# Expert loop: token rows fetched two tiles ahead, and four of six weight chunks split ahead of each tile

A Trainium2 kernel in raw Bass, reviewed for correctness before it was run.

## The reference

~~~python
import math
import jax, jax.numpy as jnp
from jax import lax
import numpy as np
D_MODEL = 1024
BATCH = 1
SEQ = 1024
DEPTH = 1
MIX_WIDTH = D_MODEL
ATT_WIDTH = MIX_WIDTH // 2
SGU_WIDTH = MIX_WIDTH - ATT_WIDTH
DIFF_HEADS = 4
DIFF_HEAD_DIM = ATT_WIDTH // DIFF_HEADS // 2
DIFF_VALUE_DIM = 2 * DIFF_HEAD_DIM
ROPE_DIM = DIFF_HEAD_DIM // 4
ROPE_THETA = 500000.0
QBLOCK = 128
SGU_GROUPS = 4
SGU_GROUP_WIDTH = SGU_WIDTH // SGU_GROUPS
CHUNK = 128
Q_COLS = DIFF_HEADS * 2 * DIFF_HEAD_DIM
K_COLS = DIFF_HEADS * 2 * DIFF_HEAD_DIM
V_COLS = DIFF_HEADS * DIFF_VALUE_DIM
IN_COLS = Q_COLS + K_COLS + V_COLS + 2 * SGU_WIDTH
N_GROUPS = 4
EXPERTS_PER_GROUP = 8
N_EXPERTS = N_GROUPS * EXPERTS_PER_GROUP
TOP_K_IN_GROUP = 2
D_FF_EXPERT = D_MODEL // 2
RMS_EPS = 1e-6
NEG_INF = -1e30
kernel_name = "hymba_diffattn_sgu_hmoe_layer"
def rms_norm(x, g):
    xf = x.astype(jnp.float32)
    y = xf * lax.rsqrt(jnp.mean(xf * xf, axis=-1, keepdims=True) + RMS_EPS)
    return (y * g.astype(jnp.float32)).astype(x.dtype)
def layer_norm(x, g, b):
    xf = x.astype(jnp.float32)
    mu = jnp.mean(xf, axis=-1, keepdims=True)
    xc = xf - mu
    y = xc * lax.rsqrt(jnp.mean(xc * xc, axis=-1, keepdims=True) + RMS_EPS)
    return (y * g.astype(jnp.float32) + b.astype(jnp.float32)).astype(x.dtype)
def rope_tables(positions):
    inv_freq = ROPE_THETA ** (-jnp.arange(0, ROPE_DIM, 2, dtype=jnp.float32) / ROPE_DIM)
    ang = positions.astype(jnp.float32)[..., None] * inv_freq
    return jnp.cos(ang), jnp.sin(ang)
def apply_partial_rope(x, cos, sin):
    half = ROPE_DIM // 2
    c = cos[:, :, None, None, :]
    s = sin[:, :, None, None, :]
    x1 = x[..., :half].astype(jnp.float32)
    x2 = x[..., half:ROPE_DIM].astype(jnp.float32)
    r1 = (x1 * c - x2 * s).astype(x.dtype)
    r2 = (x1 * s + x2 * c).astype(x.dtype)
    return jnp.concatenate([r1, r2, x[..., ROPE_DIM:]], axis=-1)
def diff_attention(q, k, v, lam):
    B, S, H, _, d = q.shape
    nb = S // QBLOCK
    kt = k.transpose(0, 2, 3, 1, 4)
    vt = v.transpose(0, 2, 1, 3)
    qb = q.transpose(0, 2, 3, 1, 4).reshape(B, H, 2, nb, QBLOCK, d).transpose(3, 0, 1, 2, 4, 5)
    key_pos = jnp.arange(S)
    def block(args):
        q_blk, i = args
        s = jnp.einsum('bhmqd,bhmkd->bhmqk', q_blk, kt, preferred_element_type=jnp.float32)
        q_pos = i * QBLOCK + jnp.arange(QBLOCK)
        mask = key_pos[None, :] <= q_pos[:, None]
        s = jnp.where(mask, s, NEG_INF)
        p = jax.nn.softmax(s, axis=-1)
        a = p[:, :, 0] - lam * p[:, :, 1]
        return jnp.einsum('bhqk,bhkv->bhqv', a.astype(vt.dtype), vt)
    out = lax.map(block, (qb, jnp.arange(nb)))
    return out.transpose(1, 0, 3, 2, 4).reshape(B, S, H, DIFF_VALUE_DIM)
def spatial_gating(u, v, ln_g, ln_b, w_s, b_s):
    B, S, _ = v.shape
    nc = S // CHUNK
    vn = layer_norm(v, ln_g, ln_b)
    vc = vn.reshape(B, nc, CHUNK, SGU_GROUPS, SGU_GROUP_WIDTH)
    w = w_s * jnp.tril(jnp.ones((CHUNK, CHUNK), dtype=w_s.dtype))
    s = jnp.einsum('gts,bcsgd->bctgd', w, vc) + b_s.T[None, None, :, :, None]
    return u * s.reshape(B, S, SGU_WIDTH)
def hier_moe(h, wg, bg, we, be, w_gate, w_up, w_down):
    B, S, D = h.shape
    T = B * S
    xt = h.reshape(T, D)
    g_logits = (xt @ wg).astype(jnp.float32) + bg.astype(jnp.float32)
    g_probs = jax.nn.softmax(g_logits, axis=-1)
    p_grp, grp = lax.top_k(g_probs, 1)
    e_logits = ((xt @ we).astype(jnp.float32) + be.astype(jnp.float32)).reshape(T, N_GROUPS, EXPERTS_PER_GROUP)
    e_logits = jnp.take_along_axis(e_logits, grp[:, :, None], axis=1)[:, 0]
    top_logit, top_e = lax.top_k(e_logits, TOP_K_IN_GROUP)
    gates = p_grp * jax.nn.softmax(top_logit, axis=-1)
    flat_id = (grp * EXPERTS_PER_GROUP + top_e).reshape(-1)
    order = jnp.argsort(flat_id)
    tok = order // TOP_K_IN_GROUP
    xs = xt[tok]
    sizes = jnp.bincount(flat_id, length=N_EXPERTS).astype(jnp.int32)
    hg = lax.ragged_dot(xs, w_gate, sizes)
    hu = lax.ragged_dot(xs, w_up, sizes)
    ys = lax.ragged_dot(jax.nn.silu(hg) * hu, w_down, sizes)
    ys = ys * gates.reshape(-1)[order][:, None].astype(ys.dtype)
    out = jnp.zeros((T, D), dtype=ys.dtype).at[tok].add(ys)
    return out.reshape(B, S, D)
def setup_inputs(seed: int = 0) -> dict:
    key = jax.random.key(seed)
    ks = jax.random.split(key, 24)
    f32 = jnp.float32
    L = DEPTH
    def nrm(k, shape, scale):
        return jax.random.normal(k, shape, f32) * scale
    x = jax.random.normal(ks[0], (BATCH, SEQ, D_MODEL), f32)
    offset = jax.random.randint(ks[1], (BATCH, 1), 0, 4096, dtype=jnp.int32)
    positions = (offset + jnp.arange(SEQ, dtype=jnp.int32)[None, :]).astype(jnp.int32)
    return {
        "x": x,
        "positions": positions,
        "norm_mix_g": 1.0 + nrm(ks[2], (L, D_MODEL), 0.02),
        "w_in": nrm(ks[3], (L, D_MODEL, IN_COLS), D_MODEL ** -0.5),
        "q_norm_g": 1.0 + nrm(ks[4], (L, DIFF_HEAD_DIM), 0.02),
        "k_norm_g": 1.0 + nrm(ks[5], (L, DIFF_HEAD_DIM), 0.02),
        "lambda_q1": nrm(ks[6], (L, DIFF_HEAD_DIM), 0.1),
        "lambda_k1": nrm(ks[7], (L, DIFF_HEAD_DIM), 0.1),
        "lambda_q2": nrm(ks[8], (L, DIFF_HEAD_DIM), 0.1),
        "lambda_k2": nrm(ks[9], (L, DIFF_HEAD_DIM), 0.1),
        "diff_out_norm_g": 1.0 + nrm(ks[10], (L, DIFF_VALUE_DIM), 0.02),
        "sgu_ln_g": 1.0 + nrm(ks[11], (L, SGU_WIDTH), 0.02),
        "sgu_ln_b": nrm(ks[12], (L, SGU_WIDTH), 0.02),
        "sgu_w": nrm(ks[13], (L, SGU_GROUPS, CHUNK, CHUNK), 0.5 * CHUNK ** -0.5),
        "sgu_b": 1.0 + nrm(ks[14], (L, SGU_GROUPS, CHUNK), 0.01),
        "sgu_out_norm_g": 1.0 + nrm(ks[15], (L, SGU_GROUPS, SGU_GROUP_WIDTH), 0.02),
        "w_out": nrm(ks[16], (L, MIX_WIDTH, D_MODEL), MIX_WIDTH ** -0.5),
        "norm_ffn_g": 1.0 + nrm(ks[17], (L, D_MODEL), 0.02),
        "router_group_w": nrm(ks[18], (L, D_MODEL, N_GROUPS), D_MODEL ** -0.5),
        "router_group_b": nrm(ks[19], (L, N_GROUPS), 0.01),
        "router_expert_w": nrm(ks[20], (L, D_MODEL, N_EXPERTS), D_MODEL ** -0.5),
        "router_expert_b": nrm(ks[21], (L, N_EXPERTS), 0.01),
        "expert_w_gate": nrm(ks[22], (L, N_EXPERTS, D_MODEL, D_FF_EXPERT), D_MODEL ** -0.5),
        "expert_w_up": nrm(jax.random.fold_in(ks[22], 1), (L, N_EXPERTS, D_MODEL, D_FF_EXPERT), D_MODEL ** -0.5),
        "expert_w_down": nrm(ks[23], (L, N_EXPERTS, D_FF_EXPERT, D_MODEL), D_FF_EXPERT ** -0.5),
    }
def reference(x, positions, norm_mix_g, w_in, q_norm_g, k_norm_g, lambda_q1, lambda_k1,
              lambda_q2, lambda_k2, diff_out_norm_g, sgu_ln_g, sgu_ln_b, sgu_w, sgu_b,
              sgu_out_norm_g, w_out, norm_ffn_g, router_group_w, router_group_b,
              router_expert_w, router_expert_b, expert_w_gate, expert_w_up, expert_w_down):
    B, S, _ = x.shape
    cos, sin = rope_tables(positions)
    scale = DIFF_HEAD_DIM ** -0.5
    h = x
    for l in range(DEPTH):
        lambda_init = 0.8 - 0.6 * math.exp(-0.3 * l)
        hn = rms_norm(h, norm_mix_g[l])
        proj = hn @ w_in[l]
        q, k, v, su, sv = jnp.split(
            proj, [Q_COLS, Q_COLS + K_COLS, Q_COLS + K_COLS + V_COLS, Q_COLS + K_COLS + V_COLS + SGU_WIDTH], axis=-1)
        q = q.reshape(B, S, DIFF_HEADS, 2, DIFF_HEAD_DIM)
        k = k.reshape(B, S, DIFF_HEADS, 2, DIFF_HEAD_DIM)
        v = v.reshape(B, S, DIFF_HEADS, DIFF_VALUE_DIM)
        q = apply_partial_rope(rms_norm(q, q_norm_g[l]), cos, sin) * scale
        k = apply_partial_rope(rms_norm(k, k_norm_g[l]), cos, sin)
        lam = (jnp.exp(jnp.sum(lambda_q1[l].astype(jnp.float32) * lambda_k1[l].astype(jnp.float32)))
               - jnp.exp(jnp.sum(lambda_q2[l].astype(jnp.float32) * lambda_k2[l].astype(jnp.float32)))
               + lambda_init)
        att = diff_attention(q, k, v, lam)
        att = rms_norm(att, diff_out_norm_g[l]) * (1.0 - lambda_init)
        att = att.reshape(B, S, ATT_WIDTH)
        su = jax.nn.gelu(su, approximate=False)
        sv = jax.nn.gelu(sv, approximate=False)
        sg = spatial_gating(su, sv, sgu_ln_g[l], sgu_ln_b[l], sgu_w[l], sgu_b[l])
        sg = rms_norm(sg.reshape(B, S, SGU_GROUPS, SGU_GROUP_WIDTH), sgu_out_norm_g[l]).reshape(B, S, SGU_WIDTH)
        mix = jnp.concatenate([att, sg], axis=-1)
        h = h + mix @ w_out[l]
        hn = rms_norm(h, norm_ffn_g[l])
        h = h + hier_moe(hn, router_group_w[l], router_group_b[l], router_expert_w[l], router_expert_b[l],
                         expert_w_gate[l], expert_w_up[l], expert_w_down[l])
    return h
_drawn_inputs = setup_inputs
def setup_inputs(seed=0):
    import zlib
    import numpy as np
    out = dict(_drawn_inputs(seed))
    spreads = {}
    factors = {'q_norm_g': 3.97,
     'k_norm_g': 3.273,
     'lambda_q1': 3.238,
     'lambda_k2': 6.891,
     'diff_out_norm_g': 10.377,
     'sgu_ln_g': 113.301,
     'sgu_ln_b': 145.698,
     'sgu_b': 200.0,
     'sgu_out_norm_g': 9.292,
     'router_group_b': 25.046,
     'router_expert_b': 24.66,
     'norm_ffn_g': 5.072}
    for name, (base, spread) in spreads.items():
        noise = np.random.default_rng([zlib.crc32(name.encode()), seed]).standard_normal(out[name].shape)
        drawn = base * np.exp(spread * noise) if base else spread * noise
        out[name] = __import__('jax').numpy.asarray(drawn.astype(out[name].dtype))
    for name, factor in factors.items():
        out[name] = (out[name] * factor).astype(out[name].dtype)
    return out
~~~

## The kernel before

This version passed the check below.

Parts that the change does not touch are left out, as marked.

~~~python
from contextlib import ExitStack
import numpy as np
import concourse.bass as bass
from concourse import mybir
ALU = mybir.AluOpType
ACT = mybir.ActivationFunctionType
AX = mybir.AxisListType
F32 = mybir.dt.float32
F32R = mybir.dt.float32r
BF16 = mybir.dt.bfloat16
I32 = mybir.dt.int32
P = 128
BANK = 512
KB = 1024
D = 1024
SEQ = 1024
T = SEQ // P
KD = D // P
H = 4
DH = 64
QK = 2 * H
ROPE = DH // 4
HALF = ROPE // 2
THETA = 500000.0
G = 4
WB = 512
NB_IN, NB_OUT = 5, 2
EPS = 1e-6
LAMBDA_INIT = 0.2
NEG = -1e30
NG, EG = 4, 8
NE = NG * EG
F = 512
OVER = 2 * SEQ // P - 1
NT = NE + OVER + 1
NTHR = SEQ // P - 1
EMPTY = 1 << 20
SV, SU, Q, K, V = range(5)
COLUMN = {Q: 0, K: 1, V: 2, SU: 3, SV: 4}
STEPS_IN = NB_IN * KD
STEPS = STEPS_IN + NB_OUT * KD
CHUNKS = 6
AHEAD = 3
CHUNK = 3 * D * F // CHUNKS // P
RAW, RING = 8, 4
def build(nc, x, positions, norm_mix_g, w_in, q_norm_g, k_norm_g, lambda_q1, lambda_k1, lambda_q2,
          lambda_k2, diff_out_norm_g, sgu_ln_g, sgu_ln_b, sgu_w, sgu_b, sgu_out_norm_g, w_out,
          norm_ffn_g, router_group_w, router_group_b, router_expert_w, router_expert_b,
          expert_w_gate, expert_w_up, expert_w_down, out):
    ctx = ExitStack()
    with ctx:
        hn2_dram = nc.dram_tensor("hn2_rows", [SEQ, D], F32).ap()
        y_dram = nc.dram_tensor("expert_rows", [2 * SEQ, D], F32).ap()
        table_dram = nc.dram_tensor("slot_table", [P * NT, 2], I32).ap()
        base = -(-nc.sbuf_base // 64) * 64
        A = base + 31 * KB
        B = A + 64 * KB
        C = B + 80 * KB
        at_const = [base]
        def place(name, shape, dt, offset):
            return nc.alloc_sbuf_tensor_at(name, shape, dt, offset=offset)
        def const(name, shape, dt):
            size = int(np.prod(shape[1:])) * (2 if dt == BF16 else 4)
            t = place(name, shape, dt, at_const[0])
            at_const[0] += -(-size // 32) * 32
            assert at_const[0] <= A, name
            return t
        ident = const("ident", [P, P], F32)
        identb = const("identb", [P, P], BF16)
        causal = const("causal", [P, P], BF16)
        earlier = const("earlier", [P, P], BF16)
        onesb = const("onesb", [P, P], BF16)
        gmix = const("gmix", [P, D], F32)
        gffn = const("gffn", [P, D], F32)
        lng = const("lng", [P, WB], F32)
        lnb = const("lnb", [P, WB], F32)
        gsgu = const("gsgu", [P, WB], F32)
        gatt = const("gatt", [P, P], F32)
        gq = const("gq", [P, DH], F32)
        gk = const("gk", [P, DH], F32)
        lam4 = const("lam4", [P, 4, DH], F32)
        lam = const("lam", [P, 8], F32)
        wsT = const("wsT", [P, G, P], F32)
        bs = const("bs", [P, G], F32)
        router = const("router", [P, KD, NG + NE], F32)
        rbias = const("rbias", [P, NG + NE], F32)
        posi = const("posi", [P, T], I32)
        posf = const("posf", [P, T], F32)
        ang = const("ang", [P, 4, T, HALF], F32)
        cs = const("cs", [P, T, HALF], F32)
        sn = const("sn", [P, T, HALF], F32)
        ss = const("ss", [P, T], F32)
        rs = const("rs", [P, T], F32)
        ss2 = const("ss2", [P, T], F32)
        rs2 = const("rs2", [P, T], F32)
        stat = const("stat", [P, 6], F32)
        mv = const("mv", [P, T, 2], F32)
        lnr = const("lnr", [P, 2], F32)
        half = const("half", [P, QK], F32)
        sums = const("sums", [P, 2, QK], F32)
        inv = const("inv", [P, 2, QK], F32)
        sq = const("sq", [P, 2, WB], F32)
        rp = const("rp", [P, 4, QK, HALF], F32)
        nmax = const("nmax", [P, 2 * H * T], F32)
# ... lines 105 to 133 left out
        w_lo = place("w_lo", [P, RING, WB], F32R, C + 24 * KB)
        ew_raw = place("ew_raw", [P, CHUNKS, CHUNK], F32, B)
        ew_lo = place("ew_lo", [P, CHUNKS, CHUNK], F32R, B)
        ew_hi = place("ew_hi", [P, CHUNKS, CHUNK], F32R, B + CHUNKS * CHUNK * 4)
        xg = place("xg", [P, D], F32, C + 16 * KB)
        xT_hi = place("xT_hi", [P, KD, P], F32R, C + 20 * KB)
# ... lines 140 to 144 left out
        R = A + 38 * KB
# ... lines 146 to 162 left out
        thr = scratch("thr", [P, NTHR])
        ocol = scratch("ocol", [P, OVER + 1])
        eid = scratch("eid", [P, OVER + 1])
        total = scratch("total", [P, T + 1, NE])
        nover = scratch("nover", [P, NE])
# ... lines 168 to 184 left out
        cmpt = place("cmpt", [P, NE, NE], F32, A + 60 * KB)
        init = place("init", [P, 2 * NT], I32, W0 + 15 * KB)
        slots = place("slots", [P, NT, 2], I32, A + 56 * KB)
        eidi = place("eidi", [P, 2, OVER + 1], I32, A + 57 * KB)
        PS = [ctx.enter_context(nc.psum_tensor(f"ps{i}", [P, 2 * BANK], F32)) for i in range(4)]
        def bank(i):
            return PS[i // 2][:, BANK * (i % 2):BANK * (i % 2) + BANK]
        def sem(name):
            return ctx.enter_context(nc.semaphore(name))
# ... lines 194 to 219 left out
        eid_ready, rtab, init_ready, zeroed = sem("eid_ready"), sem("rtab"), sem("init_ready"), sem("zeroed")
        ew_in = [sem(f"ew_in{c}") for c in range(CHUNKS)]
        ew_hi_done, ew_lo_done = sem("ew_hi_done"), sem("ew_lo_done")
        rows_in, rows_turned, xT_hi_done, xT_lo_done = sem("rows_in"), sem("rows_turned"), sem("xT_hi_done"), sem("xT_lo_done")
        chunk_used, silu_done, hid_done, hid_turned, actT_hi_done, actT_lo_done = (
            sem(n) for n in ("chunk_used", "silu_done", "hid_done", "hid_turned", "actT_hi_done", "actT_lo_done"))
        ya_done, yb_done, y_out, idx_first, idx1_set, idx2_set, moe_done = (
            sem(n) for n in ("ya_done", "yb_done", "y_out", "idx_first", "idx1_set", "idx2_set", "moe_done"))
        yin_sem = [sem(f"yin{t}") for t in range(T)]
        h1_done, h2_done, out_done = sem("h1_done"), sem("h2_done"), sem("out_done")
# ... lines 230 to 245 left out
        SMALL = [(lng[:, :], sgu_ln_g.broadcast_to([P, WB])), (lnb[:, :], sgu_ln_b.broadcast_to([P, WB])),
# ... lines 247 to 263 left out
        def _(sp):
# ... lines 265 to 279 left out
            sp.wait_ge(w_used, STEPS)
            for c in range(CHUNKS):
                sp.dma_start(by_row(ew_raw, c), expert_chunk(0, c)).then_inc(ew_in[c], 16)
            with sp.Fori(0, NE - 1) as i:
                for c in range(CHUNKS):
                    sp.wait_ge(chunk_used, CHUNKS * i + c + 1)
                    sp.dma_start(by_row(ew_raw, c), expert_chunk(i + 1, c)).then_inc(ew_in[c], 16)
            sp.wait_ge(eid_ready, 2)
            with sp.Fori(0, OVER) as o:
                e = sp.value_load(eidi[0:1, 0, bass.ds(o, 1)], min_val=0, max_val=NE)
                with sp.If(e < NE):
                    weights = sp.value_load(eidi[0:1, 1, bass.ds(o, 1)], min_val=0, max_val=NE - 1)
                    for c in range(CHUNKS):
                        sp.wait_ge(chunk_used, CHUNKS * (NE - 1) + CHUNKS * o + c + 1)
                        sp.dma_start(by_row(ew_raw, c), expert_chunk(weights, c)).then_inc(ew_in[c], 16)
            sp.wait_ge(moe_done, 1)
# ... lines 296 to 302 left out
        def _(pool):
# ... lines 304 to 375 left out
                r = inv[:, n % 2, 0:vectors]
                pool.wait_ge(sums_done, n + 1)
                link(rstd(r, sums[:, n % 2, 0:vectors], width))
                link(pool.tensor_tensor(mt, mt, r.unsqueeze(2).broadcast_to([P, vectors, width]), ALU.mult))
                if m is su:
                    pool.tensor_tensor(su[:, t, :], su[:, t, :], gsgu[:, :], ALU.mult).then_inc(sg_done, 1)
                    continue
                gain = (gq if m is q else gk if m is k else gatt)[:, :].unsqueeze(1).broadcast_to([P, vectors, width])
                ins = pool.tensor_tensor(mt, mt, gain, ALU.mult)
                if m is att:
                    ins.then_inc(att_done, 1)
                else:
                    link(ins)
                    rotate(mt, t)
            for t in range(T):
                pool.wait_ge(ss2_ready, t + 1)
                rstd(rs2[:, t:t + 1], ss2[:, t:t + 1], D).then_inc(rs2_ready, 1)
            pool.wait_ge(w_used, STEPS)
            pool.memset(init[:, :], EMPTY).then_inc(init_ready, 1)
            pool.wait_ge(init_ready, 1)
            pool.dma_start(table_dram.rearrange("(p a) c -> p (a c)", p=P), init[:, :]).then_inc(table_init, 16)
            pool.iota(revg[:, :], pattern=[[-1, NG]], base=NG, channel_multiplier=0,
                      allow_small_or_imprecise_dtypes=True).then_inc(rtab, 1)
            pool.iota(reve[:, :], pattern=[[-1, NE]], base=NE, channel_multiplier=0,
                      allow_small_or_imprecise_dtypes=True).then_inc(rtab, 1)
            pool.iota(ecol[:, :], pattern=[[1, NE]], base=0, channel_multiplier=0,
                      allow_small_or_imprecise_dtypes=True).then_inc(rtab, 1)
            pool.iota(thr[:, :], pattern=[[P, NTHR]], base=P, channel_multiplier=0,
                      allow_small_or_imprecise_dtypes=True).then_inc(rtab, 1)
            pool.iota(ocol[:, :], pattern=[[1, OVER + 1]], base=0, channel_multiplier=0,
                      allow_small_or_imprecise_dtypes=True).then_inc(rtab, 1)
            pool.iota(pairs[:, :, :, 0], pattern=[[0, 2], [P, T]], base=0, channel_multiplier=1).then_inc(rtab, 1)
            pool.iota(pairs[:, :, :, 1], pattern=[[SEQ, 2], [P, T]], base=0, channel_multiplier=1).then_inc(rtab, 1)
            link(pool.memset(tri[:, :, :], 1.0))
            pool.affine_select(out=tri[:, :, :], in_=tri[:, :, :], compare_op=ALU.is_ge, fill=0.0, base=0,
                               pattern=[[1, NE], [-1, NE]], channel_multiplier=0).then_inc(rtab, 1)
            pool.memset(xg[:, :], 0.0).then_inc(zeroed, 1)
            pool.wait_ge(zeroed, 1)
            pool.wait_ge(table_init, 16)
            pool.wait_ge(slots_ready, 1)
            pool.wait_ge(rtab, 8)
            for c in range(2):
                for t in range(T):
                    pool.indirect_dma_start(
                        out=table_dram, out_offset=bass.IndirectOffsetOnAxis(ap=sloti[:, c, t:t + 1], axis=0),
                        in_=pairs[:, c, t, :], in_offset=None).then_inc(table_out, 16)
            pool.wait_ge(table_out, 16 * 2 * T)
            pool.dma_start(slots[:, :, :], table_dram.rearrange("(p a) c -> p a c", p=P)).then_inc(slots_in, 16)
            pool.wait_ge(slots_in, 16)
            last_token, last_row = pool.to_reg(SEQ - 1), pool.to_reg(2 * SEQ - 1)
            def fetch_rows(i, is_set, times):
                pool.tensor_copy(idx1[:, :], slots[:, bass.ds(i, 1), 0]).then_inc(is_set, 1)
                for b in range(2):
                    pool.wait_ge(hn2_out[b], 16 * T // 2)
                pool.wait_ge(is_set, times)
                pool.indirect_dma_start(
                    out=xg[:, :], out_offset=None, in_=hn2_dram,
                    in_offset=bass.IndirectOffsetOnAxis(ap=idx1[:, 0:1], axis=0),
                    bounds_check=last_token, oob_is_err=False).then_inc(rows_in, 16)
            def tile(i):
                tiles, loads = pool.snap(i + 1), pool.snap(16 * i + 16)
                pool.wait_ge(rows_turned, tiles)
                pool.wait_ge(rows_in, loads)
                pool.tensor_copy(idx2[:, :], slots[:, bass.ds(i, 1), 1]).then_inc(idx2_set, 1)
                fetch_rows(tiles, idx1_set, tiles)
                pool.wait_ge(slots_in, 16)
                pool.wait_ge(ya_done, tiles)
                pool.wait_ge(yb_done, tiles)
                pool.wait_ge(idx2_set, tiles)
                pool.indirect_dma_start(
                    out=y_dram, out_offset=bass.IndirectOffsetOnAxis(ap=idx2[:, 0:1], axis=0),
                    in_=y[:, :], in_offset=None,
                    bounds_check=last_row, oob_is_err=False).then_inc(y_out, 16)
                pool.wait_ge(y_out, loads)
            fetch_rows(0, idx_first, 1)
            with pool.Fori(0, NE) as i:
                tile(i)
            pool.wait_ge(eid_ready, 2)
            with pool.Fori(0, OVER) as o:
                e = pool.value_load(eidi[0:1, 0, bass.ds(o, 1)], min_val=0, max_val=NE)
                with pool.If(e < NE):
                    tile(o + NE)
            pool.memset(idx2[:, :], 0).then_inc(moe_done, 1)
        @block.scalar
        def _(act):
            def copy(dst, src):
                return nc.scalar.activation(dst, src, ACT.Copy)
            def square_x(t):
                act.wait_ge(x_in[t % 4], 16 * (t // 4 + 1))
                if t:
                    act.wait_ge(ss_ready, t)
                nc.scalar.activation(sq1[:, :], xin[:, t % 4, :], ACT.Square,
                                     accum_out=ss[:, t:t + 1]).then_inc(ss_ready, 1)
            def split_w(s):
                act.wait_ge(w_in_sem[s % RAW], 16 * (s // RAW + 1))
                if s >= RING:
                    act.wait_ge(w_used, s - RING + 1)
                copy(w_hi[:, s % RING, :], w_raw[:, s % RAW, :]).then_inc(w_hi_done, 1)
            square_x(0)
            for t in range(T):
                if t + 1 < T:
                    square_x(t + 1)
                act.wait_ge(x_turned, t + 1)
                copy(hn_hi[:, :, P * t:P * t + P], PS[t % 2][:, :].rearrange("p (k n) -> p k n", n=P))\
                    .then_inc(hn_hi_done, 1)
            for s in range(RING):
                split_w(s)
            act.wait_ge(rope_arg, 2)
            nc.scalar.activation(sn[:, :, :], ang[:, 2], ACT.Sin).then_inc(sin_done, 1)
            nc.scalar.activation(cs[:, :, :], ang[:, 3], ACT.Sin).then_inc(sin_done, 1)
            act.wait_ge(lam_dot, 1)
            nc.scalar.activation(lam[:, 2:4], lam[:, 0:2], ACT.Exp).then_inc(lam_exp, 1)
            def evacuate(j):
                for t in range(T):
                    if t < T - 1:
                        act.wait_ge(acc_ready, (T - 1) * j + t + 1)
                    else:
                        act.wait_ge(w_used, KD * (j + 1))
                    dst = {SV: sv, SU: su, Q: q, K: k, V: v}[j]
                    nc.scalar.activation(dst[:, t, :], bank(t), ACT.Gelu if j in (SV, SU) else ACT.Copy)\
                        .then_inc(acc_out, 1)
            for s in range(STEPS_IN):
                if s % KD == KD - 1:
                    evacuate(s // KD)
                split_w(s + RING)
            for t in range(T):
                act.wait_ge(qk_turned, 2 * t + 1)
                copy(qT[:, :, P * t:P * t + P], bank(6).rearrange("p (h n) -> p h n", n=P)).then_inc(qT_done, 1)
            def turned_out(u, groups):
                n = u // H + 1
                for g0 in range(0, n, 4):
                    w = min(4, n - g0)
                    act.wait_ge(a_turned, groups + 1)
                    if u >= 2:
                        act.wait_ge(o_ready, u - 1)
                    copy(probT[:, u % 2, g0:g0 + w, :], bank(6)[:, 0:P * w].rearrange("p (k n) -> p k n", n=P))\
                        .then_inc(aT_done, 1)
                    groups += 1
                return groups
            groups = 0
            for u in range(H * T):
                n = u // H + 1
                for m in range(2):
                    act.wait_ge(max_done, 2 * u + m + 1)
                    if u >= 2:
                        act.wait_ge(a_turned, done_groups(u - 2))
                    nc.scalar.activation(prob[:, u % 2, m, 0:P * n], PS[(2 * u + m) % 3][:, 0:P * n], ACT.Exp,
                                         bias=nmax[:, 2 * u + m:2 * u + m + 1],
                                         accum_out=lsum[:, u, m:m + 1]).then_inc(exp_done, 1)
                if u >= 1:
                    groups = turned_out(u - 1, groups)
            groups = turned_out(H * T - 1, groups)
            for t in range(T):
                act.wait_ge(mix_turned, t + 1)
                copy(mix_hi[:, :, P * t:P * t + P], PS[t % 2][:, :].rearrange("p (k n) -> p k n", n=P))\
                    .then_inc(mix_hi_done, 1)
            for s in range(STEPS_IN + RING, STEPS):
                split_w(s)
            for t in range(T):
                act.wait_ge(h_ready, T + t + 1)
                if t:
                    act.wait_ge(ss2_ready, t)
                nc.scalar.activation(sq2[:, :], h[:, t, :], ACT.Square,
                                     accum_out=ss2[:, t:t + 1]).then_inc(ss2_ready, 1)
            for t in range(T):
                act.wait_ge(hn2_ready, t + 1)
                act.dma_start(hn2_dram[P * t:P * t + P, :], hn2[:, t % 2, :]).then_inc(hn2_out[t % 2], 16)
                act.wait_ge(h_turned, t + 1)
                if t:
                    act.wait_ge(logits, t)
                copy(hnT2[:, :, :], PS[t % 2][:, :].rearrange("p (k n) -> p k n", n=P)).then_inc(hT_done, 1)
            act.wait_ge(gd_ready, 1)
            nc.scalar.activation(gexp[:, :, :], gd[:, :, :], ACT.Exp).then_inc(gexp_done, 1)
            act.wait_ge(dm_ready, 1)
            nc.scalar.activation(r8["e2"][:, :], r8["dm"][:, :], ACT.Exp).then_inc(e2_done, 1)
            def split_chunks(i, chunks):
                for c in chunks:
                    act.wait_ge(ew_in[c], 16 * i + 16)
                    copy(ew_hi[:, c, :], ew_raw[:, c, :]).then_inc(ew_hi_done, 1)
            def turn_rows(i):
                act.wait_ge(rows_turned, i + 1)
                copy(xT_hi[:, :, :], PS[1][:, :].rearrange("p (k n) -> p k n", n=P)).then_inc(xT_hi_done, 1)
            def tile(i, ahead):
                split_chunks(i, range(AHEAD, 4))
                act.wait_ge(chunk_used, CHUNKS * i + 2)
                nc.scalar.activation(gact[:, :], bank(0), ACT.Silu).then_inc(silu_done, 1)
                split_chunks(i, range(4, CHUNKS))
                act.wait_ge(hid_turned, i + 1)
                copy(actT_hi[:, :, :], bank(4).rearrange("p (k n) -> p k n", n=P)).then_inc(actT_hi_done, 1)
                turn_rows(i + 1)
                if ahead:
                    split_chunks(i + 1, range(AHEAD - 1))
                act.wait_ge(chunk_used, CHUNKS * i + CHUNKS)
                copy(y[:, 0:BANK], bank(6)).then_inc(ya_done, 1)
                if ahead:
                    split_chunks(i + 1, range(AHEAD - 1, AHEAD))
            act.wait_ge(w_used, STEPS)
            split_chunks(0, range(AHEAD))
            turn_rows(0)
            with act.Fori(0, NE - 1) as i:
                tile(i, True)
            tile(NE - 1, False)
            act.wait_ge(eid_ready, 2)
            with act.Fori(0, OVER) as o:
                e = act.value_load(eidi[0:1, 0, bass.ds(o, 1)], min_val=0, max_val=NE)
                with act.If(e < NE):
                    split_chunks(o + NE, range(AHEAD))
                    tile(o + NE, False)
        @block.vector
        def _(dve):
            steps = [0]
            def link(ins):
                steps[0] += 1
                ins.then_inc(dve_step, 1)
                dve.wait_ge(dve_step, steps[0])
            def residual(j):
                dve.wait_ge(hx_in, 16)
                for t in range(T):
                    if t < T - 1:
                        dve.wait_ge(acc_ready, (T - 1) * (NB_IN + j) + t + 1)
                    else:
                        dve.wait_ge(w_used, STEPS_IN + KD * (j + 1))
                    dst = h[:, t, WB * j:WB * j + WB]
                    dve.tensor_tensor(dst, bank(t), dst, ALU.add).then_inc(h_ready, 1)
            def take_logits(t):
                dve.wait_ge(logits, t + 1)
                dve.tensor_tensor(lg[:, t, :], bank(4 + t % 2)[:, 0:NG + NE], rbias[:, :], ALU.add).then_inc(lg_done, 1)
            dve.wait_ge(gmix_in, 16)
            def scale_x(t):
                dve.wait_ge(rs_ready, t + 1)
                if t >= 2:
                    dve.wait_ge(x_turned, t - 1)
                dve.scalar_tensor_tensor(out=xs[:, t % 2, :], in0=xin[:, t % 4, :], scalar=rs[:, t:t + 1],
                                         in1=gmix[:, :], op0=ALU.mult, op1=ALU.mult).then_inc(xs_ready, 1)
            def lower(dst, turned, hi, t):
                return dve.tensor_tensor(dst[:, :, P * t:P * t + P],
                                         turned.rearrange("p (k n) -> p k n", n=P),
                                         hi[:, :, P * t:P * t + P].bitcast(F32), ALU.subtract)
            scale_x(0)
            for t in range(T):
                if t + 1 < T:
                    scale_x(t + 1)
                dve.wait_ge(hn_hi_done, t + 1)
                lower(hn_lo, PS[t % 2][:, :], hn_hi, t).then_inc(hn_lo_done, 1)
            def split_w(s):
                dve.wait_ge(w_hi_done, s + 1)
                dve.tensor_tensor(w_lo[:, s % RING, :], w_raw[:, s % RAW, :], w_hi[:, s % RING, :].bitcast(F32),
                                  ALU.subtract).then_inc(w_lo_done, 1)
            for s in range(RING):
                split_w(s)
            dve.wait_ge(small_in, 16 * len(SMALL))
            link(dve.tensor_copy(posf[:, :], posi[:, :]))
            for i in range(HALF):
                link(dve.tensor_scalar(ang[:, 0, :, i], posf[:, :], float(np.float32(THETA ** (-2.0 * i / ROPE))), None,
                                       ALU.mult))
            a0, turns, a2, a3 = (ang[:, i] for i in range(4))
            ROUND = 1.5 * 2.0 ** 23
# ... lines 633 to 639 left out
            LIM = 3.1415925
# ... lines 641 to 768 left out
            for t in range(T):
                link(dve.tensor_tensor(total[:, t + 1, :], total[:, t, :],
                                       bank(7)[:, NE * t:NE * t + NE], ALU.add))
            link(dve.tensor_tensor(pos[:, :, :], bank(6)[:, 0:T * NE].rearrange("p (t e) -> p t e", e=NE),
                                   total[:, 0:T, :], ALU.add))
            link(dve.tensor_tensor(cmpt[:, :, 0:NTHR], total[:, T, :].unsqueeze(2).broadcast_to([P, NE, NTHR]),
                                   thr[:, :].unsqueeze(1).broadcast_to([P, NE, NTHR]), ALU.is_gt))
            link(dve.reduce_sum(nover[:, :], cmpt[:, :, 0:NTHR], AX.X))
            link(dve.tensor_tensor(cmpt[:, :, :], tri[:, :, :], nover[:, :].unsqueeze(1).broadcast_to([P, NE, NE]),
                                   ALU.mult))
            link(dve.reduce_sum(cum[:, :], cmpt[:, :, :], AX.X))
            link(dve.tensor_tensor(cmpt[:, 0:OVER + 1, :], cum[:, :].unsqueeze(1).broadcast_to([P, OVER + 1, NE]),
                                   ocol[:, :].unsqueeze(2).broadcast_to([P, OVER + 1, NE]), ALU.is_le))
            link(dve.reduce_sum(eid[:, :], cmpt[:, 0:OVER + 1, :], AX.X))
            link(dve.tensor_tensor(offs[:, :], cum[:, :], nover[:, :], ALU.subtract))
            link(dve.tensor_tensor(offs[:, :], offs[:, :], ecol[:, :], ALU.subtract))
            link(dve.tensor_scalar(offs[:, :], offs[:, :], float(NE - 1), None, ALU.add))
            link(dve.tensor_copy(posn[:, :, :], pos[:, :, :]))
            link(dve.tensor_scalar(qti[:, :, :], posn[:, :, :], 7, None, ALU.arith_shift_right))
            link(dve.tensor_copy(qt[:, :, :], qti[:, :, :]))
            link(dve.tensor_tensor(ev[:, :, :], qt[:, :, :], offs[:, :].unsqueeze(1).broadcast_to(es), ALU.add))
            link(dve.tensor_scalar(rk[:, :, :], qt[:, :, :], 0.0, None, ALU.is_gt))
            link(dve.tensor_tensor(ev[:, :, :], ev[:, :, :], rk[:, :, :], ALU.mult))
            link(dve.scalar_tensor_tensor(out=ev[:, :, :], in0=pos[:, :, :], scalar=float(NT), in1=ev[:, :, :],
                                          op0=ALU.mult, op1=ALU.add))
            link(dve.scalar_tensor_tensor(out=ev[:, :, :], in0=qt[:, :, :], scalar=float(-P * NT), in1=ev[:, :, :],
                                          op0=ALU.mult, op1=ALU.add))
            link(dve.tensor_tensor(ev[:, :, :], ev[:, :, :], ecol[:, :].unsqueeze(1).broadcast_to(es), ALU.add))
            for oh, s in ((oh1, "slot1"), (oh2, "slot2")):
                link(dve.tensor_tensor(rk[:, :, :], oh[:, :, :], ev[:, :, :], ALU.mult))
                link(dve.reduce_sum(R8[s], rk[:, :, :], AX.X))
            link(dve.tensor_copy(sloti[:, 0, :], R8["slot1"]))
            dve.tensor_copy(sloti[:, 1, :], R8["slot2"]).then_inc(slots_ready, 1)
            dve.tensor_copy(eidi[:, 0, :], eid[:, :]).then_inc(eid_ready, 1)
            dve.tensor_scalar(eidi[:, 1, :], eid[:, :], float(NE - 1), None, ALU.min).then_inc(eid_ready, 1)
            dve.wait_ge(gexp_done, 1)
            link(dve.reduce_sum(R8["gsum"], gexp[:, :, :], AX.X))
            dve.wait_ge(e2_done, 1)
            link(dve.tensor_scalar(R8["den"], R8["e2"], 1.0, None, ALU.add))
            link(dve.tensor_tensor(R8["den"], R8["den"], R8["gsum"], ALU.mult))
            link(dve.reciprocal(R8["gate1"], R8["den"]))
            link(dve.tensor_tensor(R8["gate2"], R8["gate1"], R8["e2"], ALU.mult))
            def split_chunks(i, chunks):
                for c in chunks:
                    dve.wait_ge(ew_hi_done, CHUNKS * i + c + 1)
                    dve.tensor_tensor(ew_lo[:, c, :], ew_raw[:, c, :], ew_hi[:, c, :].bitcast(F32), ALU.subtract)\
                        .then_inc(ew_lo_done, 1)
            def turn_rows(i):
                dve.wait_ge(xT_hi_done, i + 1)
                dve.tensor_tensor(xT_lo[:, :, :], PS[1][:, :].rearrange("p (k n) -> p k n", n=P),
                                  xT_hi[:, :, :].bitcast(F32), ALU.subtract).then_inc(xT_lo_done, 1)
            def tile(i, ahead):
                split_chunks(i, range(AHEAD, CHUNKS))
                dve.wait_ge(chunk_used, CHUNKS * i + 4)
                dve.wait_ge(silu_done, i + 1)
                dve.tensor_tensor(hid[:, :], bank(1), gact[:, :], ALU.mult).then_inc(hid_done, 1)
                dve.wait_ge(actT_hi_done, i + 1)
                dve.tensor_tensor(actT_lo[:, :, :], bank(4).rearrange("p (k n) -> p k n", n=P),
                                  actT_hi[:, :, :].bitcast(F32), ALU.subtract).then_inc(actT_lo_done, 1)
                turn_rows(i + 1)
                if ahead:
                    split_chunks(i + 1, range(AHEAD - 1))
                dve.wait_ge(chunk_used, CHUNKS * i + CHUNKS)
                dve.tensor_copy(y[:, BANK:], bank(7)).then_inc(yb_done, 1)
                if ahead:
                    split_chunks(i + 1, range(AHEAD - 1, AHEAD))
            split_chunks(0, range(AHEAD))
            turn_rows(0)
            with dve.Fori(0, NE - 1) as i:
                tile(i, True)
            tile(NE - 1, False)
            with dve.Fori(0, OVER) as o:
                e = dve.value_load(eidi[0:1, 0, bass.ds(o, 1)], min_val=0, max_val=NE)
                with dve.If(e < NE):
                    split_chunks(o + NE, range(AHEAD))
                    tile(o + NE, False)
            for t in range(T):
                dve.wait_ge(yin_sem[t], 16)
                dve.scalar_tensor_tensor(out=h[:, t, :], in0=yin[:, t, 0, :], scalar=r8["gate1"][:, t:t + 1],
                                         in1=h[:, t, :], op0=ALU.mult, op1=ALU.add).then_inc(h1_done, 1)
                dve.wait_ge(h1_done, t + 1)
                dve.scalar_tensor_tensor(out=h[:, t, :], in0=yin[:, t, 1, :], scalar=r8["gate2"][:, t:t + 1],
                                         in1=h[:, t, :], op0=ALU.mult, op1=ALU.add).then_inc(h2_done, 1)
        @block.tensor
        def _(pe):
            pe.wait_ge(made, 5)
            def turn(dst, src, n=KD):
                for b in range(n):
                    ins = pe.transpose(dst[:, P * b:P * b + P], src[:, P * b:P * b + P], ident[:, :])
                return ins
            for t in range(T):
                pe.wait_ge(xs_ready, t + 1)
                if t >= 2:
                    pe.wait_ge(hn_lo_done, t - 1)
                turn(PS[t % 2][:, :], xs[:, t % 2, :]).then_inc(x_turned, 1)
            pe.wait_ge(ws_masked, 1)
            for g in range(G):
                ins = pe.transpose(bank(7)[:, P * g:P * g + P], wsm[:, g, :], ident[:, :])
            ins.then_inc(ws_turned, 1)
            pe.wait_ge(hn_lo_done, T)
            def project(s, hi, lo):
                j, kk = s // KD, s % KD
                pe.wait_ge(w_lo_done, s + 1)
                for t in range(T):
                    if kk == 0 and j and j != NB_IN:
                        if j < NB_IN:
                            pe.wait_ge(acc_out, T * (j - 1) + t + 1)
                        else:
                            pe.wait_ge(h_ready, t + 1)
                    if s == 0 and t == 7:
                        pe.wait_ge(ws_out, 1)
                    rows = slice(P * t, P * t + P)
                    w = w_hi[:, s % RING, :]
                    pe.matmul(bank(t), lo[:, kk, rows], w, start=(kk == 0), stop=False)
                    pe.matmul(bank(t), hi[:, kk, rows], w_lo[:, s % RING, :], start=False, stop=False)
                    ins = pe.matmul(bank(t), hi[:, kk, rows], w, start=False, stop=(kk == KD - 1))
                    if kk == KD - 1 and t < T - 1:
                        ins.then_inc(acc_ready, 1)
                ins.then_inc(w_used, 1)
            for s in range(STEPS_IN):
                project(s, hn_hi, hn_lo)
            for t in range(T):
                pe.wait_ge(acc_out, NB_IN * T)
                pe.wait_ge(qk_done, 2 * (T + t + 1))
                if t:
                    pe.wait_ge(qT_done, t)
                turn(bank(6), q[:, t, :], H).then_inc(qk_turned, 1)
# ... lines 896 to 976 left out
            def turn_rows(i, part):
                if part == 0:
                    pe.wait_ge(rows_in, 16 * i + 16)
                cols = slice(BANK * part, BANK * part + BANK)
                ins = turn(PS[1][:, cols], xg[:, cols], KD // 2)
                if part:
                    ins.then_inc(rows_turned, 1)
            def product(dst, hi, lo, w_hi, w_lo, first, last):
                pe.matmul(dst, hi, w_hi, start=first, stop=False)
                pe.matmul(dst, hi, w_lo, start=False, stop=False)
                return pe.matmul(dst, lo, w_hi, start=False, stop=last)
            def tile(i):
                pe.wait_ge(xT_lo_done, i + 1)
                for side in range(2):
                    for kk in range(KD):
                        c, row = 2 * side + kk // (KD // 2), kk % (KD // 2)
                        if row == 0:
                            pe.wait_ge(ew_lo_done, CHUNKS * i + c + 1)
                        ins = product(bank(side), xT_hi[:, kk, :], xT_lo[:, kk, :], by_row(ew_hi, c)[:, row, :],
                                      by_row(ew_lo, c)[:, row, :], kk == 0, kk == KD - 1)
# ... lines 997 to 1004 left out
                for kk in range(F // P):
                    c, row = 4 + kk // 2, kk % 2
                    if row == 0:
                        pe.wait_ge(ew_lo_done, CHUNKS * i + c + 1)
                    for b in range(2):
                        cols = slice(BANK * b, BANK * b + BANK)
# ... lines 1011 to 1021 left out
            pe.wait_ge(eid_ready, 2)
            with pe.Fori(0, OVER) as o:
                e = pe.value_load(eidi[0:1, 0, bass.ds(o, 1)], min_val=0, max_val=NE)
                with pe.If(e < NE):
                    tile(o + NE)
_INS = ["x", "positions", "norm_mix_g", "w_in", "q_norm_g", "k_norm_g", "lambda_q1", "lambda_k1", "lambda_q2",
# ... lines 1028 to 1030 left out
def kernel(**inputs):
# ... lines 1032 to 1037 left out
    for name in _INS:
        a = _np.ascontiguousarray(inputs[name])
        arrays[f"in_{name}"] = a
        args.append(nc.dram_tensor(f"in_{name}", a.shape, _mybir.dt.from_np(a.dtype), kind="ExternalInput").ap())
    args.append(nc.dram_tensor("out_0", (1, SEQ, D), F32, kind="ExternalOutput").ap())
# ... lines 1043 to 1046 left out
~~~

## The change

The change deepens the prefetch of the expert loop. The pool queue now gathers the token rows of tile i+2 as soon as the tensor engine has turned the rows of tile i+1, so the gather is hidden behind a whole tile of matmuls. `AHEAD` goes from 3 to 4, so all gate and up chunks of the next expert are split into high and low parts before its tile begins, two before and two after the result copy. The slot table gets one more empty column for the extra prefetch at the end.

~~~diff
--- before.py
+++ after.py
@@ -31,17 +31,17 @@
 NG, EG = 4, 8
 NE = NG * EG
 F = 512
 OVER = 2 * SEQ // P - 1
-NT = NE + OVER + 1
+NT = NE + OVER + 2
 NTHR = SEQ // P - 1
 EMPTY = 1 << 20
 SV, SU, Q, K, V = range(5)
 COLUMN = {Q: 0, K: 1, V: 2, SU: 3, SV: 4}
 STEPS_IN = NB_IN * KD
 STEPS = STEPS_IN + NB_OUT * KD
 CHUNKS = 6
-AHEAD = 3
+AHEAD = 4
 CHUNK = 3 * D * F // CHUNKS // P
 RAW, RING = 8, 4
 def build(nc, x, positions, norm_mix_g, w_in, q_norm_g, k_norm_g, lambda_q1, lambda_k1, lambda_q2,
           lambda_k2, diff_out_norm_g, sgu_ln_g, sgu_ln_b, sgu_w, sgu_b, sgu_out_norm_g, w_out,
@@ -433,22 +433,27 @@
                     in_offset=bass.IndirectOffsetOnAxis(ap=idx1[:, 0:1], axis=0),
                     bounds_check=last_token, oob_is_err=False).then_inc(rows_in, 16)
             def tile(i):
                 tiles, loads = pool.snap(i + 1), pool.snap(16 * i + 16)
-                pool.wait_ge(rows_turned, tiles)
-                pool.wait_ge(rows_in, loads)
+                turned, fetched = pool.snap(i + 2), pool.snap(16 * i + 48)
+                pool.wait_ge(rows_turned, turned)
                 pool.tensor_copy(idx2[:, :], slots[:, bass.ds(i, 1), 1]).then_inc(idx2_set, 1)
-                fetch_rows(tiles, idx1_set, tiles)
+                fetch_rows(turned, idx1_set, tiles)
                 pool.wait_ge(slots_in, 16)
                 pool.wait_ge(ya_done, tiles)
                 pool.wait_ge(yb_done, tiles)
                 pool.wait_ge(idx2_set, tiles)
                 pool.indirect_dma_start(
                     out=y_dram, out_offset=bass.IndirectOffsetOnAxis(ap=idx2[:, 0:1], axis=0),
                     in_=y[:, :], in_offset=None,
                     bounds_check=last_row, oob_is_err=False).then_inc(y_out, 16)
+                pool.wait_ge(rows_in, fetched)
                 pool.wait_ge(y_out, loads)
             fetch_rows(0, idx_first, 1)
+            pool.wait_ge(rows_turned, 1)
+            pool.wait_ge(rows_in, 16)
+            fetch_rows(1, idx_first, 2)
+            pool.wait_ge(rows_in, 32)
             with pool.Fori(0, NE) as i:
                 tile(i)
             pool.wait_ge(eid_ready, 2)
             with pool.Fori(0, OVER) as o:
@@ -555,21 +560,20 @@
             def turn_rows(i):
                 act.wait_ge(rows_turned, i + 1)
                 copy(xT_hi[:, :, :], PS[1][:, :].rearrange("p (k n) -> p k n", n=P)).then_inc(xT_hi_done, 1)
             def tile(i, ahead):
-                split_chunks(i, range(AHEAD, 4))
                 act.wait_ge(chunk_used, CHUNKS * i + 2)
                 nc.scalar.activation(gact[:, :], bank(0), ACT.Silu).then_inc(silu_done, 1)
-                split_chunks(i, range(4, CHUNKS))
+                split_chunks(i, range(AHEAD, CHUNKS))
                 act.wait_ge(hid_turned, i + 1)
                 copy(actT_hi[:, :, :], bank(4).rearrange("p (k n) -> p k n", n=P)).then_inc(actT_hi_done, 1)
                 turn_rows(i + 1)
                 if ahead:
-                    split_chunks(i + 1, range(AHEAD - 1))
+                    split_chunks(i + 1, range(AHEAD // 2))
                 act.wait_ge(chunk_used, CHUNKS * i + CHUNKS)
                 copy(y[:, 0:BANK], bank(6)).then_inc(ya_done, 1)
                 if ahead:
-                    split_chunks(i + 1, range(AHEAD - 1, AHEAD))
+                    split_chunks(i + 1, range(AHEAD // 2, AHEAD))
             act.wait_ge(w_used, STEPS)
             split_chunks(0, range(AHEAD))
             turn_rows(0)
             with act.Fori(0, NE - 1) as i:
@@ -826,13 +830,13 @@
                 dve.tensor_tensor(actT_lo[:, :, :], bank(4).rearrange("p (k n) -> p k n", n=P),
                                   actT_hi[:, :, :].bitcast(F32), ALU.subtract).then_inc(actT_lo_done, 1)
                 turn_rows(i + 1)
                 if ahead:
-                    split_chunks(i + 1, range(AHEAD - 1))
+                    split_chunks(i + 1, range(AHEAD // 2))
                 dve.wait_ge(chunk_used, CHUNKS * i + CHUNKS)
                 dve.tensor_copy(y[:, BANK:], bank(7)).then_inc(yb_done, 1)
                 if ahead:
-                    split_chunks(i + 1, range(AHEAD - 1, AHEAD))
+                    split_chunks(i + 1, range(AHEAD // 2, AHEAD))
             split_chunks(0, range(AHEAD))
             turn_rows(0)
             with dve.Fori(0, NE - 1) as i:
                 tile(i, True)
~~~

## The check

The check is the build for the chip, then a run in the instruction-level simulator with its race detector on. The run must end, and the outputs must be finite and agree with the reference within bounds. The ways it can end:

A. it passes
B. a data race: two accesses to the same memory (SBUF, PSUM or DRAM) that nothing orders, a PSUM bank conflict among them
C. a semaphore race: a wait that different increments can meet, or an increment or clear that is not ordered with a wait and can change what the wait sees
D. deadlock or hang: instructions wait on each other for ever, whether the build finds the cycle, the simulator stops, or the run times out
E. NaN or inf turns up in an output or on the way
F. wrong values: finite, but they differ from the reference by more than the check allows
G. a read of memory that was never written or still holds another tile's data, or an access out of bounds
H. the build refuses the kernel: no space, an operand or instruction that the hardware rules do not allow, or a check of the builder such as low-precision accumulation
I. the chip stops the program with an error

## The review, before the run

**Table size.** The last possible tile is i = 32+14 = 46, and it fetches column 48. `NT` = 49 covers that. Slot arithmetic uses `NT` throughout and stays far below 2^24. `slots` takes 392 bytes of the 1 KB before `eidi`. Safe.

**`rows_in`.** The prologue brings it to 16 and then 32, waiting for each. Tile i adds 16 and waits for `fetched` = 16i+48. Only one gather is in flight at a time, so the count is unambiguous. PE in tile i needs 16i+32, which comes from pool tile i-1 or the prologue. No cycle.

**`xg`, `idx1`, `idx2`.** The gather of rows i+2 waits for `rows_turned` ≥ i+2, so PE has finished reading rows i+1. `idx1` is rewritten only after the previous gather's `rows_in` wait, and `idx2` only after `pool.wait_ge(y_out, loads)`. `idx_first` has two increments and waits for 1 and 2. `idx1_set` counts i+1. Out-of-range rows keep finite data, because `xg` is zeroed first. Safe.

**Chunk order.** ACT and DVE both go 4,5 of tile i, then 0,1 and 2,3 of tile i+1. `CHUNKS * i + c + 1` therefore still names the right increment. Chunks 4,5 come after Silu, which needs only chunks 0,1, already split. Overflow tiles split 0..3 and then 4,5. No deadlock.

**PSUM reuse.** Banks 6 and 7 are copied out before chunk 2 of the next tile is split, and PE needs that chunk before its down product. Silu's read of bank 0 precedes the next chunk 0 split. DVE's read of bank 1 precedes the next chunk 2 split. Bank 4 is held by `hid_done`, and PS[1] by `xT_lo_done`. Safe.

**`y`: the place that deserves the least trust.** There is one `y` tile. ACT writes its left half (`copy(y[:, 0:BANK], bank(6))`) and DVE its right half (`dve.tensor_copy(y[:, BANK:], bank(7))`). The pool's scatter DMA reads all of it. Neither writer waits for `y_out`; in the shown code only the pool does. ACT's and DVE's own wait there is `chunk_used`, which says nothing about the scatter.

In the old version an indirect chain protected `y`:
- Pool tile i ended with `y_out` ≥ 16i+16.
- Pool tile i+1 then fetched rows i+2.
- PE in tile i+1 needed those rows for `turn_rows(i + 2, ...)`.
- ACT's and DVE's `turn_rows(i + 2)` sit before their `y` copies of tile i+1.

The row gather was thus the token that released `y`.

In the new version rows i+2 are gathered in pool tile i, before the scatter of tile i is even issued. Take i = 0:
- The pool fetches rows 2 once `rows_turned` ≥ 2, then waits for `ya_done`, `yb_done` ≥ 1 and issues the scatter of y(0).
- PE tile 1 needs `rows_in` ≥ 48, which the gather of rows 2 alone supplies.
- ACT tile 1 passes `rows_turned` ≥ 3 and `chunk_used` ≥ 12, then writes `y`.

Nothing on that path follows `y_out` ≥ 16. The next pool action after `y_out` that another engine waits for is the gather of rows 3, which PE needs only in tile 2. The release is one tile late. SP's weight loads depend on `chunk_used` only and add no order.

In time the scatter probably finishes well before the next result copy, so values might come out right. A happens-before detector still sees a DMA read of `y` and an ACT or DVE write of it with no order between them. The DMA page of the Trainium skill says the full completion count is the ordering a kernel author has, and neither writer receives it. The only escape is a `y_out` wait, or a wait on something that follows one, among the omitted PE lines. That would be an odd place for it, since PE does not touch `y`.

The repair is a wait for `y_out` ≥ 16i in ACT and DVE before the `y` copies of tile i, or two `y` buffers with matching waits.

**Chances.** A 11, B 80, C 3, D 2, E 0, F 2, G 1, H 1, I 0.

Forecast: B

## The result

The version failed with a data race.

~~~text
RaceCondition: Single-core race (core 0)
WRITE(y_122) without proper synchronization with prior op READ(y_122) that updates y_out to 16, but this WRITE only waited on y_out >= 0. The prior op is SDMA packets on SWDGE queue 0 (qPoolDynamic) engines 0,1,2,3,4,5,6,7,8,9,10,11,12,13,14,15 (#21 on engine 0).
Prior Instruction I-1253 :  PL DMACopy wait:S[idx2_set]>=R[Pool_tmp_1245] out=[dt.float32@expert_rows_set:[[1024, 2048], [1, 1024]]] in=[dt.float32@y_122_set:[[1024, 128], [1, 1024]], dt.int32@idx2_159_set:[[1, 128], [1, 1]], R[Pool_val_2047_1204]] queue=qPoolDynamic mode=Copy oob_is_err=False cce_op=AluOpType.bypass single_packet=False ant_dge_precooked=False  update:S[y_out]+=16
Current Instruction I-3163 : DVE TensorCopy wait:S[chunk_used]>=R[DVE_tmp_3135] out=[dt.float32@y_122_set+512:[[1024, 128], [1, 512]]] in=[dt.float32@ps3_set+512:[[1024, 128], [1, 512]]]  update:S[yb_done]++1
~~~

## The repair

A later version passed the same check. Against the failing version:

~~~diff
--- before.py
+++ after.py
@@ -426,46 +426,44 @@
             def fetch_rows(i, is_set, times):
                 pool.tensor_copy(idx1[:, :], slots[:, bass.ds(i, 1), 0]).then_inc(is_set, 1)
                 for b in range(2):
                     pool.wait_ge(hn2_out[b], 16 * T // 2)
                 pool.wait_ge(is_set, times)
                 pool.indirect_dma_start(
                     out=xg[:, :], out_offset=None, in_=hn2_dram,
                     in_offset=bass.IndirectOffsetOnAxis(ap=idx1[:, 0:1], axis=0),
                     bounds_check=last_token, oob_is_err=False).then_inc(rows_in, 16)
-            def tile(i):
-                tiles, loads = pool.snap(i + 1), pool.snap(16 * i + 16)
-                turned, fetched = pool.snap(i + 2), pool.snap(16 * i + 48)
-                pool.wait_ge(rows_turned, turned)
-                pool.tensor_copy(idx2[:, :], slots[:, bass.ds(i, 1), 1]).then_inc(idx2_set, 1)
-                fetch_rows(turned, idx1_set, tiles)
+            def tile(n):
+                pool.wait_ge(rows_turned, n + 1)
+                pool.tensor_copy(idx2[:, :], slots[:, bass.ds(n - 1, 1), 1]).then_inc(idx2_set, 1)
+                fetch_rows(n + 1, idx1_set, n)
                 pool.wait_ge(slots_in, 16)
-                pool.wait_ge(ya_done, tiles)
-                pool.wait_ge(yb_done, tiles)
-                pool.wait_ge(idx2_set, tiles)
+                pool.wait_ge(ya_done, n)
+                pool.wait_ge(yb_done, n)
+                pool.wait_ge(idx2_set, n)
                 pool.indirect_dma_start(
                     out=y_dram, out_offset=bass.IndirectOffsetOnAxis(ap=idx2[:, 0:1], axis=0),
                     in_=y[:, :], in_offset=None,
                     bounds_check=last_row, oob_is_err=False).then_inc(y_out, 16)
-                pool.wait_ge(rows_in, fetched)
-                pool.wait_ge(y_out, loads)
+                pool.wait_ge(rows_in, 16 * n + 32)
+                pool.wait_ge(y_out, 16 * n)
             fetch_rows(0, idx_first, 1)
             pool.wait_ge(rows_turned, 1)
             pool.wait_ge(rows_in, 16)
             fetch_rows(1, idx_first, 2)
             pool.wait_ge(rows_in, 32)
-            with pool.Fori(0, NE) as i:
-                tile(i)
+            with pool.Fori(1, NE + 1) as n:
+                tile(n)
             pool.wait_ge(eid_ready, 2)
-            with pool.Fori(0, OVER) as o:
-                e = pool.value_load(eidi[0:1, 0, bass.ds(o, 1)], min_val=0, max_val=NE)
+            with pool.Fori(NE + 1, NE + 1 + OVER) as n:
+                e = pool.value_load(eidi[0:1, 0, bass.ds(n - (NE + 1), 1)], min_val=0, max_val=NE)
                 with pool.If(e < NE):
-                    tile(o + NE)
+                    tile(n)
             pool.memset(idx2[:, :], 0).then_inc(moe_done, 1)
         @block.scalar
         def _(act):
             def copy(dst, src):
                 return nc.scalar.activation(dst, src, ACT.Copy)
             def square_x(t):
                 act.wait_ge(x_in[t % 4], 16 * (t // 4 + 1))
                 if t:
                     act.wait_ge(ss_ready, t)
@@ -564,18 +562,19 @@
                 act.wait_ge(chunk_used, CHUNKS * i + 2)
                 nc.scalar.activation(gact[:, :], bank(0), ACT.Silu).then_inc(silu_done, 1)
                 split_chunks(i, range(AHEAD, CHUNKS))
                 act.wait_ge(hid_turned, i + 1)
                 copy(actT_hi[:, :, :], bank(4).rearrange("p (k n) -> p k n", n=P)).then_inc(actT_hi_done, 1)
                 turn_rows(i + 1)
                 if ahead:
                     split_chunks(i + 1, range(AHEAD // 2))
                 act.wait_ge(chunk_used, CHUNKS * i + CHUNKS)
+                act.wait_ge(idx2_set, i + 1)
                 copy(y[:, 0:BANK], bank(6)).then_inc(ya_done, 1)
                 if ahead:
                     split_chunks(i + 1, range(AHEAD // 2, AHEAD))
             act.wait_ge(w_used, STEPS)
             split_chunks(0, range(AHEAD))
             turn_rows(0)
             with act.Fori(0, NE - 1) as i:
                 tile(i, True)
             tile(NE - 1, False)
@@ -827,18 +826,19 @@
                 dve.wait_ge(silu_done, i + 1)
                 dve.tensor_tensor(hid[:, :], bank(1), gact[:, :], ALU.mult).then_inc(hid_done, 1)
                 dve.wait_ge(actT_hi_done, i + 1)
                 dve.tensor_tensor(actT_lo[:, :, :], bank(4).rearrange("p (k n) -> p k n", n=P),
                                   actT_hi[:, :, :].bitcast(F32), ALU.subtract).then_inc(actT_lo_done, 1)
                 turn_rows(i + 1)
                 if ahead:
                     split_chunks(i + 1, range(AHEAD // 2))
                 dve.wait_ge(chunk_used, CHUNKS * i + CHUNKS)
+                dve.wait_ge(idx2_set, i + 1)
                 dve.tensor_copy(y[:, BANK:], bank(7)).then_inc(yb_done, 1)
                 if ahead:
                     split_chunks(i + 1, range(AHEAD // 2, AHEAD))
             split_chunks(0, range(AHEAD))
             turn_rows(0)
             with dve.Fori(0, NE - 1) as i:
                 tile(i, True)
             tile(NE - 1, False)
             with dve.Fori(0, OVER) as o:
~~~

## Which parts matter

Each of these was run through the same check:

- only the part of the repair at lines 456 to 462 (from `with pool.Fori(0, NE) as i:`) of the failing version: was refused by the build ("IndexError: For AP AP { tensor: Py(0x7f0028a40e00), offset: Int(0), ap: BoxedI64Pairs([[98, 128], [2, 49], [1, 2]]), const_val: None, runtime_checks: RuntimeChecks(None), dep_tracking_offset: None }, index DynSlice(start=RuntimeValue(val=BinaryOp(left=RuntimeValue(val=RegisterHandles(handles=(RegisterHandle(name="Pool_Pool___fori_1265_i_snap_1268", engine=Pool),)), min_val=33, max_val=47, guaranteed_mod_val=0, out_of_modulus=1), right=RuntimeValue(val=2, min_val=2, max_val=2, guaranteed_mod_val=0, out_of_modulus=2), op=add), min_val=35, max_val=49, guara")
- the repair without its part at lines 435 to 444 (from `def tile(i):`) of the failing version: was refused by the build ("IndexError: For AP AP { tensor: Py(0x7fd1e274ce00), offset: Int(0), ap: BoxedI64Pairs([[98, 128], [2, 49], [1, 2]]), const_val: None, runtime_checks: RuntimeChecks(None), dep_tracking_offset: None }, index DynSlice(start=RuntimeValue(val=BinaryOp(left=RuntimeValue(val=RegisterHandles(handles=(RegisterHandle(name="Pool_Pool___fori_1263_i_snap_1266", engine=Pool),)), min_val=33, max_val=47, guaranteed_mod_val=0, out_of_modulus=1), right=RuntimeValue(val=2, min_val=2, max_val=2, guaranteed_mod_val=0, out_of_modulus=2), op=add), min_val=35, max_val=49, guara")
- the repair without its part at lines 456 to 462 (from `with pool.Fori(0, NE) as i:`) of the failing version: was refused by the build ("IndexError: For AP AP { tensor: Py(0x7fec4f240ea0), offset: Int(0), ap: BoxedI64Pairs([[98, 128], [2, 49], [1, 2]]), const_val: None, runtime_checks: RuntimeChecks(None), dep_tracking_offset: None }, index DynSlice for dimension 1 may be out of range: dim.start bounded by [Some(-1), 30] may be negative. This range may be overly conservative - you can refine it with nc.s_assert_within/ge/le() /   line 1047, in kernel: build(nc, *args) /   line 302, in build: @block.gpsimd")
- only the part of the repair at lines 449 to 450 (from `pool.wait_ge(rows_in, fetched)`) of the failing version: failed with a data race, as before
- only the part of the repair at lines 573 to 573 (from `copy(y[:, 0:BANK], bank(6)).then_inc(ya_done, 1)`) of the failing version: failed with a data race, as before
- only the part of the repair at lines 836 to 836 (from `dve.tensor_copy(y[:, BANK:], bank(7)).then_inc(yb_done, 1)`) of the failing version: failed with a data race, as before

## Why

**The fault.** There is one tile `y`. ACT writes its left half with `copy(y[:, 0:BANK], bank(6))`, DVE its right half with `dve.tensor_copy(y[:, BANK:], bank(7))`, and the pool's scatter reads all of it. Neither writer waits for `y_out`. Before the change a detour ordered them: pool tile i ended with `pool.wait_ge(y_out, loads)`, and only then did pool tile i+1 gather rows i+2. ACT and DVE cannot reach their `y` copy of tile i+1 without those rows, because `turn_rows(i + 1)` stands before the copy in each tile.

`fetch_rows(turned, idx1_set, tiles)` moved that gather one tile earlier, ahead of the scatter it used to follow.

**The message, counted out.** "updates y_out to 16" is the first scatter, in pool tile 0. Pool tile 0 runs in this order:
- It waits for `rows_turned` ≥ 2.
- It gathers rows 2, which takes `rows_in` from 32 to 48.
- It waits for `ya_done` and `yb_done` ≥ 1.
- It issues the scatter.

The DVE write must be the one in tile 1:
- Tile 0's write is what `yb_done` ≥ 1 reports, so it precedes the scatter.
- Tile 1's write comes after DVE's `turn_rows(2)`. That waits on `xT_hi_done`, which waits on `rows_turned` ≥ 3, which waits on `rows_in` ≥ 48. The gather of rows 2 brings the count from 32 to 48, and it says nothing of the scatter. The wait on `chunk_used` adds nothing about `y_out` either, hence "only waited on y_out >= 0".
- Tile 2's write needs `rows_in` ≥ 64. That comes from the gather in pool tile 1, which follows `y_out` ≥ 16, so it is ordered.

The release is thus exactly one tile late.

**The repair.** The curing lines are `act.wait_ge(idx2_set, i + 1)` and `dve.wait_ge(idx2_set, i + 1)`, each before its `y` copy. The pool makes increment i+1 of `idx2_set` at the start of its tile i, after the previous tile's wait for `y_out` ≥ 16i. The wait therefore carries the completion of scatter i-1 to the writer. This is a real order and a cure. By reading it closes no cycle: the pool's increment needs `rows_turned` ≥ i+2, which ACT has already waited for in `turn_rows(i + 1)`, and the end of pool tile i-1, which rests on the `y` copies of tile i-1 and on earlier gathers.

Both waits are needed. Each one alone failed with a data race as before. ACT's wait comes after its `xT_hi_done` increment and its splits of the next tile's chunks 0 and 1, so it gives DVE's copy of that tile nothing, and DVE's wait gives ACT's copy nothing.

**The rest of the repair** renumbers the pool's tile from i to n = i+1 and drops the snapped values. By reading, its waits have the same numbers and the same order. The runs that split the renumbering were refused by the build because the slot index could leave its range, so they decide nothing about the race. The run with only the lines at 449 to 450 raced as before. There `tile` still takes i, so `n` is not the tile number, and the run shows little more than that those lines do not protect `y`.

**Not settled.** The two waits without the renumbering were not run, so the need for the renumbering is open; reading finds none. A direct wait for `y_out` ≥ 16i in both writers was not run either. The passing version keeps `AHEAD = 4`, the larger `NT` and the deeper gather, so none of these is at fault in itself.

## On a chip

It could do harm: if the scatter of one tile were still reading `y` when ACT or DVE copied the next tile's result, rows of `expert_rows` could receive the next tile's values in place of their own, and nothing in the shown code would notice. The Trainium skill's DMA page gives the completion semaphore as the ordering an author has, and neither writer received it; whether the scatter would ever take that long is a matter of timing that nothing shown measures.

## The review in hindsight

The review was right, in both letter and place. The deciding step was to ask what had released `y` before the change, since neither writer waits on `y_out`. It found that "The row gather was thus the token that released `y`" and then saw that the new order issues that gather before the scatter. Its walk with i = 0 reaches the same scatter and the same tile as the tool: it follows ACT's copy of tile 1 against scatter 0, and the tool names DVE's copy of that tile. The statement "The release is one tile late" is confirmed by the counts.

Its proposed repair waits on `y_out` directly, while the passing version waits on `idx2_set`, whose increment already follows the `y_out` wait. The direct form was not run. Its demand that both ACT and DVE wait is borne out by the two single-wait runs, each of which still raced. No real flaw shows in the steps.

## What to carry to other kernels

When a prefetch is moved earlier, list every wait that used to stand before it on its queue, and ask which other buffers those waits protected through it. Here the gather of the next rows was the only thing that carried the scatter's completion to the writers of `y`. Check, for each engine that writes a buffer, that some wait before its write follows the completion of every earlier reader: here a wait in one of two writers left the race in place.
